# A change to a kernel

A Trainium2 kernel in Tile for eight cores. Each change is traced through the code before it is run; then its result is given, and at the end why.

## The inputs

From the reference program:

~~~python
D_MODEL = 1024
BATCH = 1
SEQ = 512
DEPTH = 2
DEC_BATCH = 1
DEC_SEQ = 256
PAST_LEN = 128
HEAD_DIM = 64
DIFF_HEADS = 4
DIFF_WIDTH = DIFF_HEADS * 2 * HEAD_DIM
RWKV_HEADS = 8
RWKV_WIDTH = RWKV_HEADS * HEAD_DIM
DECAY_LORA = 64
AAA_LORA = 64
GATE_LORA = 160
RWKV_GN_EPS = 64e-5
DIL_PAIRS = ((128, 1), (512, 4), (2048, 16))
DIL_HEADS_PER_GROUP = 4
DIL_WIDTH = len(DIL_PAIRS) * DIL_HEADS_PER_GROUP * HEAD_DIM
DIL_BLOCK = 128
Q_BLOCK = 128
FFN_HIDDEN = -(-8 * D_MODEL // (3 * 256)) * 256
ROPE_THETA = 10000.0
NORM_EPS = 1e-6
SUBLN_EPS = 1e-5
NEG_INF = -1e30
kernel_name = "hybrid_diffattn_rwkv7_dilated_encoder"
~~~

The reference program's inputs, by name, type and shape, before any split over the cores:

~~~text
x_prompt: bfloat16 [1, 512, 1024]
x_sample: bfloat16 [1, 256, 1024]
mix_pre0: bfloat16 [1024]
mix_post0: bfloat16 [1024]
w_in0: bfloat16 [1024, 3072]
lam_q1: bfloat16 [64]
lam_k1: bfloat16 [64]
lam_q2: bfloat16 [64]
lam_k2: bfloat16 [64]
subln_w: bfloat16 [128]
mu_r: bfloat16 [512]
mu_k: bfloat16 [512]
mu_v: bfloat16 [512]
mu_w: bfloat16 [1024]
mu_a: bfloat16 [1024]
mu_g: bfloat16 [1024]
w0_f: bfloat16 [512]
w1_f: bfloat16 [1024, 64]
w2_f: bfloat16 [64, 512]
w0_b: bfloat16 [512]
w1_b: bfloat16 [1024, 64]
w2_b: bfloat16 [64, 512]
a0_f: bfloat16 [512]
a1_f: bfloat16 [1024, 64]
a2_f: bfloat16 [64, 512]
a0_b: bfloat16 [512]
a1_b: bfloat16 [1024, 64]
a2_b: bfloat16 [64, 512]
g1: bfloat16 [1024, 160]
g2: bfloat16 [160, 512]
k_k: bfloat16 [512]
k_a: bfloat16 [512]
r_k: bfloat16 [8, 64]
lnx_w: bfloat16 [512]
lnx_b: bfloat16 [512]
w_out0: bfloat16 [1024, 1024]
ffn_pre0: bfloat16 [1024]
ffn_post0: bfloat16 [1024]
ffn_gate0: bfloat16 [1024, 2816]
ffn_up0: bfloat16 [1024, 2816]
ffn_down0: bfloat16 [2816, 1024]
mix_pre1: bfloat16 [1024]
mix_post1: bfloat16 [1024]
w_in1: bfloat16 [1024, 2304]
w_out1: bfloat16 [768, 1024]
ffn_pre1: bfloat16 [1024]
ffn_post1: bfloat16 [1024]
ffn_gate1: bfloat16 [1024, 2816]
ffn_up1: bfloat16 [1024, 2816]
ffn_down1: bfloat16 [2816, 1024]
~~~

## The kernel

This version passes the check below. Parts that the changes do not touch are left out, as marked.

~~~python
import math
import numpy as np
import ml_dtypes
import concourse.bass as bass
from concourse import mybir
BF = mybir.dt.bfloat16
F32 = mybir.dt.float32
I32 = mybir.dt.int32
AF = mybir.ActivationFunctionType
ALU = mybir.AluOpType
AX = mybir.AxisListType
G8 = [list(range(8))]
DBG = None
D = 1024
HID = 2816
NEG = -1e30
def input_shard_spec():
    e = ("core_a", "core_b", "hbm")
    spec = {k: (None, e) for k in ("w2_f", "w2_b", "a2_f", "a2_b", "g2")}
    for k in ("w0_f", "w0_b", "a0_f", "a0_b", "k_k", "k_a", "lnx_w", "lnx_b", "mu_r", "mu_k", "mu_v"):
        spec[k] = (e,)
    spec["r_k"] = (e, None)
    return spec
def _bf(a):
    return np.ascontiguousarray(np.asarray(a, dtype=np.float32).astype(ml_dtypes.bfloat16))
def _rope(pos, scale=1.0):
    half = 32
    inv = 10000.0 ** (-np.arange(half, dtype=np.float64) / half)
    ang = np.asarray(pos, dtype=np.float64)[None, :] * inv[:, None]
    c, s = np.cos(ang), np.sin(ang)
    cos = np.concatenate([c, c, c, c], 0) * scale
    sin = np.concatenate([-s, s, -s, s], 0) * scale
    return cos, sin
def _consts():
    I = np.arange(128)
# ... lines 36 to 60 left out
def _consts_e(e):
    own = np.concatenate([2 * np.arange(256) + e, 2 * np.arange(128) + e])
    oth = np.concatenate([2 * np.arange(256) + 1 - e, 2 * np.arange(128) + 1 - e])
    out = {}
    out["qcos"], out["qsin"] = _rope(own, 0.125)
    c, s = _rope(own)
    out["ocos"], out["osin"] = c, s
    out["xcos"], out["xsin"] = _rope(oth)
    c2, s2 = c.copy(), s.copy()
    c2[:64] *= 0.125; s2[:64] *= 0.125
    out["bcos"], out["bsin"] = c2, s2
    neg = lambda ok: np.where(ok, 0.0, NEG)
    tq = 2 * np.arange(256) + e
    to = 2 * np.arange(256) + 1 - e
    for qt in range(2):
        t = tq[qt * 128:(qt + 1) * 128][:, None]
# ... lines 77 to 86 left out
def _pack(d):
    off, o, parts = {}, 0, []
    for k, v in d.items():
        off[k] = (o, v.shape[1]); o += v.shape[1]; parts.append(v)
    return off, np.concatenate(parts, 1)
def kernel(tc, ins, outs):
    nc = tc.nc
    V, S, P, T = nc.vector, nc.scalar, nc.gpsimd, nc.tensor
    pid = nc.partition_id()
    par = pid & 1
# ... lines 97 to 107 left out
    NC_, NE_ = arrC.shape[1], a0.shape[1]
    from contextlib import ExitStack
    with ExitStack() as top:
        def pool(name, bufs=1, **kw):
            return tc.tile_pool(name=name, bufs=bufs, **kw)
        pC = top.enter_context(pool("pc"))
        pR = top.enter_context(pool("pr"))
        NR = 6
        pF = top.enter_context(pool("pf", bufs=NR))
        ps = top.enter_context(tc.tile_pool(name="ps", bufs=4, space=bass.MemoryType.PSUM))
        psb = top.enter_context(tc.tile_pool(name="psb", bufs=2, space=bass.MemoryType.PSUM))
        pso = top.enter_context(tc.tile_pool(name="pso", bufs=1, space=bass.MemoryType.PSUM))
        psy = top.enter_context(tc.tile_pool(name="psy", bufs=1, space=bass.MemoryType.PSUM))
        def bank(dt=F32):
            return ps.tile([128, 512] if dt == F32 else [128, 1024], dt, name="bk", tag="bk")
        def bank2(dt=F32):
            return psb.tile([128, 512] if dt == F32 else [128, 1024], dt, name="bk2", tag="bk2")
        def bank1(dt=F32):
            return pso.tile([128, 512] if dt == F32 else [128, 1024], dt, name="bk1", tag="bk1")
        def banky(dt=F32):
            return psy.tile([128, 512] if dt == F32 else [128, 1024], dt, name="bky", tag="bky")
        ring_n, pF2 = [0], [None]
        def slot(shape, name):
            n = int(np.prod(shape[1:]))
            i = ring_n[0]
            ring_n[0] += 1
            t_ = (pF if i % 8 < 6 else pF2[0]).tile([128, 6176], BF, name=name, tag="ring")
            v = t_[:, 0:n]
            if len(shape) == 3:
                v = v.rearrange("p (a b) -> p a b", a=shape[1])
            return v
        def dma(out, in_, eng=None):
            return (eng or nc.sync).dma_start(out=out, in_=in_)
        def gate(d, after):
            tc.add_manual_dep(d.ins, after.ins.name, mybir.DependencyInfo(mybir.DependencyClass.Sync, mybir.DependencyReason.DATA), reason="pace the weight stream")
        marks = {}
        stk = ExitStack()
        pS = stk.enter_context(pool("pst"))
        stA = ExitStack()
# ... lines 147 to 152 left out
        cst = pC.tile([128, NC_], BF, name="cst")
        dma(cst[:, 0:128], cC[:, 0:128], nc.scalar)
        C = {k: cst[:, o:o + n] for k, (o, n) in offC.items()}
        ident = C["ident"]
        EV = ["mix_pre0", "mu_w", "mu_a", "mu_g"]
        vec4 = pA.tile([128, 4, 8], BF, name="vec4")
# ... lines 159 to 161 left out
        Lw = pA.tile([128, 2, 8, 64], BF, name="Lw")
        La = pA.tile([128, 2, 8, 64], BF, name="La")
        Lg = pA.tile([128, 8, 160], BF, name="Lg")
# ... lines 165 to 173 left out
        HV = [("mu_r", "mu_k"), ("mu_v", "mu_v"), ("w0_f", "w0_b"), ("a0_f", "a0_b"), ("k_k", "k_k"), ("k_a", "k_a"),
              ("r_k", "r_k")]
        hvt = pA.tile([7, 128], BF, name="hvt")
# ... lines 177 to 187 left out
        w2 = pS.tile([128, 64], BF, name="w2")
        a2 = pS.tile([128, 64], BF, name="a2")
# ... lines 190 to 192 left out
        csq = pC.tile([128, 768], BF, name="csq")
        dma(csq[:], cQ[bass.ds(par, 1), :, :].rearrange("o p f -> (o p) f"))
        E = {k: csq[:, o:o + n] for k, (o, n) in offQ.items()}
        DV = ["mix_post0", "ffn_pre0", "ffn_post0", "mix_pre1", "mix_post1", "ffn_pre1", "ffn_post1"]
        def late_loads():
            g2a = pS.tile([128, 64], BF, name="g2a")
            g2b = pS.tile([32, 64], BF, name="g2b")
            dma(g2a[:], ins["g2"][0:128, :])
            dma(g2b[:], ins["g2"][128:160, :])
            lnxw = pS.tile([128, 64], BF, name="lnxw")
            lnxb = pS.tile([128, 64], BF, name="lnxb")
            dma(lnxw[:], ins["lnx_w"][:].unsqueeze(0).to_broadcast([128, 64]))
            dma(lnxb[:], ins["lnx_b"][:].unsqueeze(0).to_broadcast([128, 64]))
            subw = pS.tile([128, 128], BF, name="subw")
            dma(subw[:], ins["subln_w"][:].unsqueeze(0).to_broadcast([128, 128]))
            lamt = pS.tile([128, 4, 64], BF, name="lamt")
            for i, n in enumerate(("lam_q1", "lam_q2", "lam_k1", "lam_k2")):
                dma(lamt[:, i], ins[n][:].unsqueeze(0).to_broadcast([128, 64]))
            vt = pS.tile([56, 128], BF, name="vt")
            for i, n in enumerate(DV):
                dma(vt[8 * i:8 * i + 8, :], ins[n].rearrange("(k p) -> k p", k=8))
            xo_tok = pA.tile([96, 1024], BF, name="xo_tok")
# ... lines 215 to 221 left out
            vc = pC.tile([128, 56], F32, name="vc")
            V.tensor_copy(vc[:], pvt[:, 0:56])
            lp = pS.tile([128, 2, 64], F32, name="lp")
            P.tensor_tensor(out=lp[:], in0=lamt[:, 0:2], in1=lamt[:, 2:4], op=ALU.mult)
            l2 = pS.tile([128, 2], F32, name="l2")
            V.tensor_reduce(out=l2[:], in_=lp[:], axis=AX.X, op=ALU.add)
            S.activation(l2[:], l2[:], AF.Exp)
            lam = pC.tile([128, 1], F32, name="lam")
            V.scalar_tensor_tensor(out=lam[:], in0=l2[:, 0:1], scalar=0.2, in1=l2[:, 1:2], op0=ALU.add, op1=ALU.subtract)
            subs = pC.tile([128, 128], F32, name="subs")
            P.tensor_scalar(out=subs[:], in0=subw[:], scalar1=0.8, scalar2=None, op0=ALU.mult)
            wo_a = pR.tile([128, 4, 1024], BF, name="wo_a", tag="woa")
            wo_r = pR.tile([128, 4, 1024], BF, name="wo_r", tag="wob")
# ... lines 235 to 237 left out
        dcol = lambda n: vc[:, 8 * DV.index(n):8 * DV.index(n) + 8]
        def rsqrt(pl, v, shape, nm, low=None, **kw):
            y = pl.tile(shape, F32, name=nm + "y", **kw)
            u = pl.tile(shape, F32, name=nm + "u", **kw)
            yi = y[:].bitcast(I32)
            V.tensor_scalar(out=yi, in0=v.bitcast(I32), scalar1=-0.5, scalar2=float(0x5F3759DF), op0=ALU.mult, op1=ALU.add)
            for i in range(2):
                V.tensor_tensor(out=u[:], in0=y[:], in1=y[:], op=ALU.mult)
                V.scalar_tensor_tensor(out=u[:], in0=u[:], scalar=-0.5, in1=v, op0=ALU.mult, op1=ALU.mult)
                if i == 1 and low is not None:
                    V.scalar_tensor_tensor(out=low, in0=u[:], scalar=1.5, in1=y[:], op0=ALU.add, op1=ALU.mult)
                V.scalar_tensor_tensor(out=y[:], in0=u[:], scalar=1.5, in1=y[:], op0=ALU.add, op1=ALU.mult)
            return y
        ss = pA.tile([128, 6], F32, name="ss")
        sqj = pA.tile([128, 2, 1024], BF, name="sqj")
        xnT = slot([128, 8, 772], "xnT")
        for c0 in (0, 513, 771):
            P.memset(xnT[:, :, c0:c0 + (2 if c0 == 513 else 1)], 0.0)
        vec4f = pA.tile([128, 4, 8], F32, name="vec4f")
        P.tensor_copy(vec4f[:], vec4[:])
        for lo, hi_ in ((0, 4), (4, 6)):
# ... lines 259 to 264 left out
            vv = pA.tile([128, hi_ - lo], F32, name="vv%d" % lo)
# ... lines 266 to 283 left out
        for n, t_, sh in (("mu_w", Lw, [128, 2, 8, 64]), ("mu_a", La, [128, 2, 8, 64]), ("mu_g", Lg, [128, 8, 160])):
            ls = pA.tile(sh, BF, name="ls" + n)
# ... lines 286 to 292 left out
        cur = pA.tile([128, 8, 96], BF, name="cur")
        xx = pA.tile([128, 8, 96], BF, name="xx")
# ... lines 295 to 298 left out
        hv = pC.tile([128, 7], F32, name="hv")
        hcol = lambda i: hv[:, i:i + 1]
        dv = pC.tile([128, 16], F32, name="dv")
        rkv = pC.tile([128, 1], BF, name="rkv")
        rkraw = pA.tile([128, 772], BF, name="rkraw")
        vraw = pA.tile([64, 772], BF, name="vraw")
# ... lines 305 to 307 left out
        hid = pA.tile([128, 4, 96], BF, name="hid")
        hidall = pA.tile([128, 8, 4, 96], BF, name="hidall")
        P.memset(hid[:, 3], 0.0)
        mix = pA.tile([128, 768], BF, name="mix")
        vm = pA.tile([64, 2, 768], BF, name="vm")
        kst = pA.tile([128, 768], BF, name="kst")
        rst2 = pA.tile([128, 768], BF, name="rst2")
        kkr = pA.tile([128, 768], BF, name="kkr")
        sq = pA.tile([128, 768], BF, name="sq")
        vk = pS.tile([128, 12], F32, name="vk")
        kk = pA.tile([128, 768], BF, name="kk")
        rkb = pA.tile([128, 12], BF, name="rkb")
        rkT = pA.tile([12, 128], BF, name="rkT")
        lw = pA.tile([128, 768], F32, name="lw")
        ta = pA.tile([128, 768], BF, name="ta")
        cs = pA.tile([128, 768], F32, name="cs")
        eR = pA.tile([128, 12, 66], BF, name="eR")
        eB = pA.tile([128, 768], BF, name="eB")
        gC = pS.tile([128, 12], F32, name="gC")
        an = pA.tile([128, 768], BF, name="an", tag="rkraw")
        km = pA.tile([128, 768], BF, name="km")
        AR = pS.tile([128, 12, 2, 64], BF, name="AR")
        BT = pS.tile([128, 768], BF, name="BT")
        KT = pS.tile([128, 768], BF, name="KT")
        kTa = pS.tile([128, 768], BF, name="kTa")
        qTa = pS.tile([128, 384], BF, name="qTa")
        va = pS.tile([128, 6, 128], BF, name="va")
        Vt = pS.tile([128, 6, 64], BF, name="Vt")
        vmu = pS.tile([128, 12], F32, name="vmu")
        Vc = pS.tile([128, 12, 64], BF, name="Vc")
        P.memset(eR[:, :, 1:2], 1.0)
        full = slice(0, 128)
        def mm_p(b, Wt, wn, rows=128):
            for k in range(8):
                T.matmul(b[0:rows, 0:512], lhsT=Wt[:, k, 0:wn], rhs=xnT[:, k, 1:513], start=(k == 0), stop=(k == 7))
        def mm_s(b, Wt, wn, rows=128):
            for k in range(8):
                T.matmul(b[0:rows, 0:256], lhsT=Wt[:, k, 0:wn], rhs=xnT[:, k, 515:771], start=(k == 0), stop=(k == 7))
        sfts = {}
        def shift_a(raw, n, mc):
            sft = pA.tile([128, 770], BF, name="sft", bufs=2)
            sfts[mc] = sft
            V.tensor_tensor(out=sft[0:n], in0=raw[:, 0:770], in1=raw[:, 2:772], op=ALU.add)
            V.tensor_scalar(out=sft[0:n], in0=sft[0:n], scalar1=dv[0:n, 2 + mc:3 + mc], scalar2=None, op0=ALU.mult)
        def shift_b(raw, n, mc, dst):
            sft = sfts[mc]
            V.scalar_tensor_tensor(out=dst[:, 0:512], in0=raw[:, 1:513], scalar=dv[0:n, mc:mc + 1], in1=sft[0:n, 0:512], op0=ALU.mult, op1=ALU.add)
            V.scalar_tensor_tensor(out=dst[:, 512:768], in0=raw[:, 515:771], scalar=dv[0:n, mc:mc + 1], in1=sft[0:n, 514:770], op0=ALU.mult, op1=ALU.add)
        def lora2(wt, idx, b0, b1):
            hv_ = hidall[:, :, idx, :]
            marks[idx] = T.matmul(b0[0:64, 0:512], lhsT=wt[0:64, :], rhs=hv_[0:64, :, 0:64], start=True, stop=True)
            T.matmul(b0[64:128, 0:512], lhsT=wt[64:128, :], rhs=hv_[64:128, :, 63::-1], start=True, stop=True)
            T.matmul(b1[0:64, 0:256], lhsT=wt[0:64, :], rhs=hv_[0:64, :, 64:96], start=True, stop=True)
            for m in range(4):
                r0 = hv_[64:128, 2 * m + 1::-1, 95:63:-1] if m == 0 else hv_[64:128, 2 * m + 1:2 * m - 1:-1, 95:63:-1]
                T.matmul(b1[64:128, m * 64:m * 64 + 64], lhsT=wt[64:128, :], rhs=r0, start=True, stop=True)
        def va_mm(bv_, lo, ts):
            for t in ts:
                c0 = 1 + t * 128 if t < 4 else 515 + (t - 4) * 128
                for k in range(8):
                    T.matmul(bv_[:, (t - lo) * 128:(t - lo + 1) * 128], lhsT=xnT[:, k, c0:c0 + 128], rhs=W_va[:, k], start=(k == 0), stop=(k == 7))
        def rope(pl, src, n, cos, sin, dsts, nm, rm=None):
            raw = pl.tile([128, 512], BF, name="rpr", bufs=2)
# ... lines 371 to 376 left out
            t1 = pl.tile([128, 512], BF, name="rpa", bufs=2)
            t2 = pl.tile([128, 512], BF, name="rpb", bufs=1)
# ... lines 379 to 385 left out
        P.tensor_scalar(out=dv[:, 0:2], in0=hv[:, 0:2], scalar1=-1.0, scalar2=1.0, op0=ALU.mult, op1=ALU.add)
        P.tensor_scalar(out=dv[:, 2:6], in0=hv[:, 0:4], scalar1=0.5, scalar2=None, op0=ALU.mult)
        P.tensor_scalar(out=dv[:, 6:7], in0=hcol(5), scalar1=0.5, scalar2=None, op0=ALU.mult)
        P.tensor_scalar(out=dv[:, 7:8], in0=hcol(5), scalar1=-0.5, scalar2=1.0, op0=ALU.mult, op1=ALU.add)
        P.tensor_scalar(out=rkv[:], in0=hcol(6), scalar1=0.5, scalar2=None, op0=ALU.mult)
# ... lines 391 to 396 left out
        V.scalar_tensor_tensor(out=xx[:], in0=xx[:], scalar=0.5, in1=cur[:], op0=ALU.mult, op1=ALU.subtract)
# ... lines 398 to 404 left out
        for i, c0, cn in ((2, 0, 128), (3, 128, 32)):
# ... lines 406 to 412 left out
        V.tensor_scalar(out=hid[:, 2:4], in0=hid[:, 2:4], scalar1=0.5, scalar2=0.5, op0=ALU.mult, op1=ALU.add)
# ... lines 414 to 436 left out
        V.tensor_scalar(out=kkr[:], in0=kst[:], scalar1=hcol(4), scalar2=None, op0=ALU.mult)
        V.tensor_copy(vraw[:, 515:771], bv1[0:64, 0:256])
        V.tensor_copy(rst2[64:128], mix[0:64])
        V.tensor_scalar(out=vk[:], in0=pss[:, 0:12], scalar1=1e-24, scalar2=None, op0=ALU.max)
# ... lines 441 to 455 left out
        V.tensor_scalar(out=lw[:], in0=lw[:], scalar1=-ce, scalar2=-ce, op0=ALU.mult, op1=ALU.add)
        V.tensor_copy(rkT[:], prk[0:12, 0:128])
        V.tensor_tensor_scan(out=cs[:], data0=C["rst"], data1=lw[:], initial=0.0, op0=ALU.mult, op1=ALU.add)
        P.tensor_scalar(out=km[:], in0=ta[:], scalar1=dv[:, 6:7], scalar2=dv[:, 7:8], op0=ALU.mult, op1=ALU.add)
        P.tensor_tensor(out=km[:], in0=km[:], in1=kst[:], op=ALU.mult)
# ... lines 461 to 473 left out
        V.tensor_scalar(out=an[:], in0=ta[:], scalar1=-0.5, scalar2=-0.5, op0=ALU.mult, op1=ALU.add)
        V.tensor_tensor(out=an[:], in0=an[:], in1=kk[:], op=ALU.mult)
        V.tensor_tensor(out=AR[:, :, 0, :], in0=c12(kk[:]), in1=eR[:, :, 1:65], op=ALU.mult)
        P.tensor_tensor(out=AR[64:128, :, 1, :], in0=c12(rst2[64:128]), in1=eR[64:128, :, 65:1:-1], op=ALU.mult)
        V.tensor_tensor(out=AR[0:64, :, 1, :], in0=c12(mix[0:64]), in1=eR[0:64, :, 2:66], op=ALU.mult)
        V.tensor_tensor(out=BT[:], in0=an[:], in1=eB[:], op=ALU.mult)
        V.tensor_tensor(out=KT[:], in0=km[:], in1=eB[:], op=ALU.mult)
# ... lines 481 to 495 left out
        V.tensor_reduce(out=vmu[:], in_=pv12, axis=AX.X, op=ALU.add)
        V.tensor_scalar(out=vmu[:], in0=vmu[:], scalar1=1.0 / 64, scalar2=None, op0=ALU.mult)
        V.tensor_tensor(out=Vc[:], in0=pv12, in1=vmu[:].unsqueeze(2).to_broadcast([128, 12, 64]), op=ALU.subtract)
# ... lines 499 to 502 left out
        BP = pS.tile([128, 768], BF, name="BP")
        KP = pS.tile([128, 768], BF, name="KP")
        pr = pS.tile([128, 768], BF, name="prr")
        P.tensor_tensor(out=c12(BP[:]), in0=c12(BT[:]), in1=gbc, op=ALU.mult)
        P.tensor_tensor(out=c12(KP[:]), in0=c12(KT[:]), in1=gbc, op=ALU.mult)
        P.tensor_tensor(out=pr[0:64], in0=mix[0:64], in1=km[0:64], op=ALU.mult)
        P.tensor_tensor(out=c12(pr[64:128]), in0=c12(rst2[64:128]), in1=c12(km[64:128])[:, :, ::-1], op=ALU.mult)
        sgn = pS.tile([128, 2, 768], BF, name="sgn")
# ... lines 511 to 514 left out
        one1 = pC.tile([1, 1], F32, name="one1")
        P.memset(one1[:], 1.0)
        POST, PRE = ("mix_post0", "ffn_post0", "mix_post1"), ("ffn_pre0", "mix_pre1", "ffn_pre1")
        wpp = pC.tile([128, 3, 8], F32, name="wpp")
# ... lines 519 to 525 left out
        def next_xw(i):
            xw = pR.tile([128, 8, 96], BF, name="xw", tag="xw")
            P.tensor_tensor(out=xw[:], in0=xT[:], in1=bk8(dcol(PRE[i])), op=ALU.mult)
            return xw
        xT = pR.tile([128, 8, 96], F32, name="xT")
# ... lines 531 to 534 left out
        stA.close()
        pF2[0] = top.enter_context(pool("pf2", bufs=2, reuse_waits="tile", side="right"))
        xw0 = next_xw(0)
        pB = stk.enter_context(pool("pb", reuse_waits="tile"))
        GM = pB.tile([128, 12, 256], BF, name="GM")
        half = (slice(0, 64), slice(64, 128))
        W3 = [0, 4, 8]
        TT = [None] * 3
# ... lines 543 to 559 left out
        Tp = pB.tile([128, 12, 64], BF, name="Tp", tag="Tp")
        TTp = pB.tile([128, 12, 64], BF, name="TTp", tag="TTp")
# ... lines 562 to 564 left out
        V.tensor_tensor(out=TTp[:], in0=GM[:, :, 0:64], in1=b12(C["lt1"]), op=ALU.mult)
        TC = []
        for g in range(3):
            t_ = pB.tile([128, 2, 4, 64], BF, name="TC%d" % g, bufs=2)
# ... lines 569 to 571 left out
        NB = {}
        for b in (2, 4, 8, 16, 32):
            NB[b] = pB.tile([128, 12, 64], BF, name="NB", bufs=3)
            (V if b == 2 else P).tensor_tensor(out=NB[b][:], in0=GM[:, :, 0:64], in1=b12(C["lt%d" % b]), op=ALU.mult)
        M = pB.tile([128, 12, 128], BF, name="M")
        BK = pB.tile([128, 12, 128], BF, name="BK")
# ... lines 578 to 596 left out
        for b in (2, 4, 8, 16, 32):
            ws = []
            for g in range(3):
# ... lines 600 to 603 left out
                Wsb = pB.tile([128, 4, 64], BF, name="Wsb%d" % g)
                S.copy(Wsb[:], w_[:, 0:256].rearrange("p (a b) -> p a b", a=4))
                ws.append(Wsb)
            for g in range(3):
# ... lines 608 to 614 left out
                tn = pB.tile([128, 2, 4, 64], BF, name="TC%d" % g, bufs=2)
# ... lines 616 to 622 left out
        W1 = pB.tile([128, 12, 128], BF, name="W1")
# ... lines 624 to 629 left out
        dG = pB.tile([128, 12, 64], BF, name="dG")
        P.tensor_tensor(out=dG[:], in0=b12(C["eye"]), in1=gC[:].unsqueeze(2).to_broadcast([128, 12, 64]), op=ALU.mult)
        PT = pB.tile([128, 12, 64], BF, name="PT", tag="Tp")
        Q = pB.tile([128, 12, 64], BF, name="Q", tag="TTp")
        ZT = pB.tile([128, 12, 64], BF, name="ZT")
# ... lines 635 to 655 left out
        Sc = pB.tile([128, 12, 64], BF, name="Sc")
# ... lines 657 to 671 left out
        py = banky()
# ... lines 673 to 693 left out
        bn = pB.tile([128, 6], F32, name="bn")
        V.tensor_copy(bn[:], pbn[:, 0:6])
        bv = pB.tile([128, 6, 64], F32, name="bv")
        P.tensor_tensor(out=bv[:], in0=Vt[:], in1=b6(bn[:]), op=ALU.mult)
        P.tensor_tensor(out=bv[:], in0=bv[:], in1=l6(lnxb[:]), op=ALU.add)
        gw = pB.tile([128, 6, 64], F32, name="gw")
        S.copy(gw[:], r6(pg))
        P.tensor_tensor(out=bv[:], in0=bv[:], in1=gw[:], op=ALU.mult)
        P.tensor_tensor(out=gw[:], in0=gw[:], in1=l6(lnxw[:]), op=ALU.mult)
        ysq = pB.tile([128, 6, 64], F32, name="ysq")
        S.activation(ysq[:], r6(py), AF.Square)
        s2 = pB.tile([128, 6], F32, name="s2")
        V.tensor_reduce(out=s2[:], in_=ysq[:], axis=AX.X, op=ALU.add)
        V.tensor_tensor(out=gw[:], in0=gw[:], in1=r6(py), op=ALU.mult)
        V.tensor_scalar(out=s2[:], in0=s2[:], scalar1=1.0 / 64, scalar2=64e-5, op0=ALU.mult, op1=ALU.add)
        ry = rsqrt(pB, s2[:], [128, 6], "ry")
        ob = pB.tile([128, 6, 64], BF, name="ob")
# ... lines 711 to 717 left out
        sd1 = pB.tile([64, 8, 96], BF, name="sd1")
# ... lines 719 to 721 left out
        rc1 = pR.tile([64, 8, 96], BF, name="rc1")
# ... lines 723 to 726 left out
        ss3 = pS.tile([128, 3], F32, name="ss3")
        for qt in range(3):
            nk, k0 = (512, 0) if qt < 2 else (256, 512)
            pcs, lc = [], pS.tile([128, 2], F32, name="lc", bufs=2)
            nm_ = pS.tile([128, 2], F32, name="nm", bufs=2)
            for c in range(2):
# ... lines 733 to 736 left out
                p_ = pS.tile([128, 512], BF, name="pc%d" % c, bufs=2)
                S.activation(p_[:, 0:nk], sc[:, 0:nk], AF.Exp, bias=nm_[:, c:c + 1], accum_out=lc[:, c:c + 1])
                pcs.append(p_)
            rc = pS.tile([128, 2], F32, name="rcl", bufs=2)
# ... lines 741 to 743 left out
            pd = pS.tile([128, 512], BF, name="pd")
# ... lines 745 to 748 left out
            pdT = pS.tile([128, 512], BF, name="pdT")
# ... lines 750 to 752 left out
            junk = pS.tile([128, 128], F32, name="junk")
            S.activation(junk[:], o_ps[:, qt * 128:qt * 128 + 128], AF.Square, accum_out=ss3[:, qt:qt + 1])
        v3 = pS.tile([128, 3], F32, name="v3")
        V.tensor_scalar(out=v3[:], in0=ss3[:], scalar1=1.0 / 128, scalar2=1e-5, op0=ALU.mult, op1=ALU.add)
        r3 = rsqrt(pS, v3[:], [128, 3], "r3")
        oa = pS.tile([128, 3, 128], BF, name="oa")
# ... lines 759 to 762 left out
        sd2 = pS.tile([128, 8, 48], BF, name="sd2")
        V.tensor_copy(sd2[:, :, 0:32], poa[:, 0:256].rearrange("p (s i) -> p s i", s=8))
        V.tensor_copy(sd2[:, :, 32:48], poa[:, 256:384].rearrange("p (s i) -> p s i", s=8))
        rc2 = pR.tile([128, 8, 48], BF, name="rc2")
        if DBG:
            DBG(tc, "oa", oa[:])
        def a2a(dst, src):
            with tc.collective(replica_groups=G8, shared_outs=[dst], sems=1) as cc:
                (rv,) = cc.sems
                inc = cc.remote_dma_broadcast_einops(dst, src, remote_sem=rv, rearrange="R p S f -> S p R f")
                cc.wait_inc(rv, inc, acquire=[dst])
        a2a(rc2[:], sd2[:])
        a2a(rc1[:], sd1[:])
        stk.close()
        pD = top.enter_context(pool("pd2", reuse_waits="tile"))
        pL = top.enter_context(pool("pl", reuse_waits="tile"))
        ones = C["ones"]
        bk8 = lambda ap, n=8: ap.unsqueeze(2).to_broadcast([128, n, 96])
        bt8 = lambda ap, n=8: ap.unsqueeze(1).to_broadcast([128, n, 96])
        k4 = lambda ap: ap[:, 0:384].rearrange("p (k f) -> p k f", k=4)
        def stats(sqt, b, nm, low=None):
            for k in range(8):
                T.matmul(b[:, 0:96], lhsT=ones, rhs=sqt[:, k, :], start=(k == 0), stop=(k == 7))
            v = pD.tile([128, 96], F32, name=nm + "v")
            V.tensor_scalar(out=v[:], in0=b[:, 0:96], scalar1=1.0 / D, scalar2=1e-6, op0=ALU.mult, op1=ALU.add)
            return rsqrt(pD, v[:], [128, 96], nm, low=low)
        def post_stats(pm):
            sqt = pD.tile([128, 8, 96], BF, name="sqt")
            S.activation(sqt[:, 0:4], k4(pm[0]), AF.Square)
            S.activation(sqt[:, 4:8], k4(pm[1]), AF.Square)
            return sqt
        def scaled(pm, w, dst):
            for k in range(8):
                S.activation(dst[:, k], pm[k // 4][:, (k % 4) * 96:(k % 4) * 96 + 96], AF.Copy, scale=w[:, k:k + 1])
        def boundary(pm, i, xw, dst, warmers=0):
            sqt = post_stats(pm)
            mww = pD.tile([128, 8, 96], BF, name="mww")
            scaled(pm, wpp[:, i], mww)
            rb = pD.tile([128, 96], BF, name="rb")
            r = stats(sqt, bank1(), "ra", low=rb[:])
            if warmers:
                warm(warmers)
            V.tensor_tensor(out=mww[:], in0=mww[:], in1=bt8(rb[:]), op=ALU.mult)
            V.tensor_tensor(out=dst, in0=mww[:], in1=xw[:], op=ALU.add)
            mw = pD.tile([128, 8, 96], F32, name="mw")
            scaled(pm, dcol(POST[i]), mw)
            def rest():
                V.tensor_tensor(out=mw[:], in0=mw[:], in1=bt8(r[:]), op=ALU.mult)
                V.tensor_tensor(out=xT[:], in0=xT[:], in1=mw[:], op=ALU.add)
                sq2 = pD.tile([128, 8, 96], BF, name="sqt")
                S.activation(sq2[:], xT[:], AF.Square)
                return sq2
            return rest
        def warm(n):
            w_ = bank()
            for _ in range(n):
                T.matmul(w_[:, 0:512], lhsT=ones, rhs=C["m4a"], start=True, stop=True)
        NCH = HID // 256
        def load_chunk(layer, c):
            t_ = slot([128, 3, 2048], "chunk")
            gk = 1 if (layer, c) == (0, 0) else "ag" if layer and c > 1 else None
            for j, n in enumerate(("gate", "up", "down")):
                w_ = ins["ffn_%s%d" % (n, layer)].rearrange("(k p) f -> p k f", p=128)
                d_ = dma(t_[:, j].rearrange("p (k f) -> p k f", k=8 if j < 2 else 2), w_[:, c * 2:c * 2 + 2, :] if j == 2 else w_[:, :, c * 256:c * 256 + 256])
                if gk is not None:
                    gate(d_, marks[gk])
            return t_
        pre = {}
        def chunk(n):
            if n < 2 * NCH and n not in pre:
                pre[n] = load_chunk(n // NCH, n % NCH)
            return pre.get(n)
        def ffn(layer, xn, rest):
            gus, tiles, rest_r = {}, {}, []
            pmf = []
            def gate_up(c, mid=None):
                tiles[c] = t_ = chunk(layer * NCH + c)
                gv = t_[:, 0].rearrange("p (k f) -> p k f", k=8)
                uv = t_[:, 1].rearrange("p (k f) -> p k f", k=8)
                gus[c] = gu = bank()
                for a in range(4):
                    wv = gv if a < 2 else uv
                    if mid and a == mid[0]:
                        mid[1]()
                    for k in range(8):
                        T.matmul(gu[:, a * 96:a * 96 + 96], lhsT=wv[:, k, (a % 2) * 128:(a % 2) * 128 + 128], rhs=xn[:, k, :], start=(k == 0), stop=(k == 7))
            def down(c, hh):
                dv_ = tiles[c][:, 2].rearrange("p (k f) -> p k f", k=2)
                for hf in range(2):
                    for kk_ in range(2):
                        for dt in range(4 * hf, 4 * hf + 4):
                            T.matmul(pmf[hf][:, (dt % 4) * 96:(dt % 4) * 96 + 96], lhsT=dv_[:, kk_, dt * 128:dt * 128 + 128], rhs=hh[:, kk_ * 96:kk_ * 96 + 96],
                                     start=(c == 0 and kk_ == 0 and dt % 4 == 0), stop=(c == NCH - 1 and kk_ == 1 and dt % 4 == 3))
            gate_up(0)
            sq2 = rest()
            gate_up(1, (2, lambda: rest_r.append(stats(sq2, banky(), "rc"))))
            r2 = rest_r[0]
            gate_up(2)
            for c in range(NCH):
                if c > 0 and c + 2 < NCH:
                    gate_up(c + 2)
                gs = pD.tile([128, 4, 96], F32, name="gs", bufs=2)
                V.tensor_tensor(out=gs[:], in0=k4(gus[c]), in1=bt8(r2[:], 4), op=ALU.mult)
                g2 = gs[:, 0:2].rearrange("p a f -> p (a f)")
                u2 = gs[:, 2:4].rearrange("p a f -> p (a f)")
                th = pD.tile([128, 192], BF, name="th", bufs=2)
                S.activation(th[:], g2, AF.Tanh, scale=0.5)
                hh = pD.tile([128, 192], BF, name="hh", bufs=3)
                V.scalar_tensor_tensor(out=g2, in0=th[:], scalar=1.0, in1=g2, op0=ALU.add, op1=ALU.mult)
                V.scalar_tensor_tensor(out=hh[:], in0=g2, scalar=0.5, in1=u2, op0=ALU.mult, op1=ALU.mult)
                if c == 0:
                    pmf.extend([bank2(), bank2()])
                down(c, hh)
            return pmf
        rcp = pR.tile([128, 4, 96], BF, name="rcp")
        marks['a2a'] = V.tensor_copy(rcp[0:64], rc1[:, 0::2, :])
        S.copy(rcp[64:128], rc1[:, 1::2, :])
        pm = [bank2(), bank2()]
        for part in range(2):
            for dt in range(8):
# ... lines 883 to 887 left out
        cse = pL.tile([128, NE_], BF, name="cse")
# ... lines 889 to 891 left out
        W1t = pL.tile([128, 8, 576], BF, name="W1t")
# ... lines 893 to 896 left out
        w1a = pR.tile([128, 4, 1024], BF, name="w1a", tag="woa")
        w1b = pR.tile([128, 2, 1024], BF, name="w1b", tag="wob")
# ... lines 899 to 901 left out
        xn = pD.tile([128, 8, 96], BF, name="xn", bufs=2)
# ... lines 903 to 907 left out
        xn1 = pD.tile([128, 8, 96], BF, name="xn", bufs=2)
        stk = ExitStack()
        pE = stk.enter_context(pool("pe"))
        stA = ExitStack()
        pA = stA.enter_context(pool("pall"))
        all1 = pA.tile([128, 8, 8, 96], BF, name="all1")
        rall = pA.tile([128, 8, 96], F32, name="rall")
        rest = boundary(pm, 1, xw1, xn1[:])
        with tc.collective(replica_groups=G8, shared_outs=[all1[:]], sems=1) as cc:
            (rv,) = cc.sems
            inc = cc.remote_dma_broadcast_einops(all1[:], xn1[:], remote_sem=rv, repeat="R p k f -> S p R k f")
            cc.wait_inc(rv, inc, acquire=[all1[:]])
        r1n = stats(rest(), banky(), "rc")
        with tc.collective(replica_groups=G8, shared_outs=[rall[:]], sems=1) as cc:
            (rv,) = cc.sems
            inc = cc.remote_dma_broadcast_einops(rall[:], r1n[:], remote_sem=rv, repeat="R p f -> S p R f")
            cc.wait_inc(rv, inc, acquire=[rall[:]])
        xw2 = next_xw(2)
        xo = pE.tile([128, 8, 768], BF, name="xo")
        for o, pe in ((0, par), (384, 1 - par)):
            V.tensor_copy(xo[:, :, o:o + 256].rearrange("p k (r i) -> p k r i", r=8), all1[:, :, :, bass.ds(pe * 48, 32)].rearrange("p r k i -> p k r i"))
            S.copy(xo[:, :, o + 256:o + 384].rearrange("p k (r i) -> p k r i", r=8), all1[:, :, :, bass.ds(pe * 48 + 32, 16)].rearrange("p r k i -> p k r i"))
        ro = pE.tile([128, 768], F32, name="ro")
        for o, pe in ((0, par), (384, 1 - par)):
            V.tensor_copy(ro[:, o:o + 256].rearrange("p (r i) -> p r i", r=8), rall[:, :, bass.ds(pe * 48, 32)])
            V.tensor_copy(ro[:, o + 256:o + 384].rearrange("p (r i) -> p r i", r=8), rall[:, :, bass.ds(pe * 48 + 32, 16)])
        prt = banky()
        for i in range(6):
            T.matmul(prt[:, i:i + 1], lhsT=ro[0:1, i * 128:i * 128 + 128], rhs=one1[0:1, 0:1], start=True, stop=True)
        rtok = pE.tile([128, 6], F32, name="rtok")
        marks["ag"] = V.tensor_copy(rtok[:], prt[:, 0:6])
        stA.close()
        pX = pE
        pE = stk.enter_context(pool("pe2", reuse_waits="tile"))
        q01 = pE.tile([128, 384], BF, name="q01")
        k01 = pE.tile([128, 768], BF, name="k01")
        q2 = pE.tile([128, 384], BF, name="q2")[64:128]
        k2 = pE.tile([128, 384], BF, name="k2")[64:128]
        vo = pE.tile([128, 3, 192], BF, name="vo")
        vx = pE.tile([128, 3, 64], BF, name="vx")
        sched = tc.manual_schedule(engines=eng3)
        sched.__enter__()
        def proj1(c0, x0):
            b = bank()
            for k in range(8):
                T.matmul(b[:, 0:384], lhsT=W1t[:, k, c0:c0 + 128], rhs=xo[:, k, x0:x0 + 384], start=(k == 0), stop=(k == 7))
            raw = pX.tile([128, 384], BF, name="rpr", bufs=2)
            V.tensor_tensor(out=raw[:], in0=b[:, 0:384], in1=ro[:, x0:x0 + 384], op=ALU.mult)
            return raw
        def turn(raw, cos, sin, dsts):
            sw = bank2()
            T.matmul(sw[:, 0:384], lhsT=C["perm"], rhs=raw[:], start=True, stop=True)
            t1 = pX.tile([128, 384], BF, name="rpa", bufs=2)
            t2 = pX.tile([128, 384], BF, name="rpb", bufs=1)
            V.tensor_tensor(out=t1[:], in0=raw[:], in1=cos, op=ALU.mult)
            V.tensor_tensor(out=t2[:], in0=sw[:, 0:384], in1=sin, op=ALU.mult)
            for o, rows in dsts:
                V.tensor_tensor(out=o, in0=t1[rows], in1=t2[rows], op=ALU.add)
        def vproj(t):
            b = bank()
            for k in range(8):
                T.matmul(b[:, 0:192], lhsT=xo[:, k, t * 128:t * 128 + 128], rhs=W1t[:, k, 384:576], start=(k == 0), stop=(k == 7))
            for k in range(8):
                T.matmul(b[:, 192:256], lhsT=xo[:, k, 384 + t * 128:384 + t * 128 + 128], rhs=W1t[:, k, 384:448], start=(k == 0), stop=(k == 7))
            S.activation(vo[:, t], b[:, 0:192], AF.Copy, scale=rtok[:, t:t + 1])
            S.activation(vx[:, t], b[:, 192:256], AF.Copy, scale=rtok[:, 3 + t:4 + t])
        specs = [((0, 0), (E["qcos"], E["qsin"], [(q01[:], full)])),
                 ((128, 0), (E["ocos"], E["osin"], [(k01[:, 0:384], full)])),
                 ((256, 0), (E["bcos"], E["bsin"], [(q2, slice(0, 64)), (k2, slice(64, 128))])),
                 ((128, 384), (E["xcos"], E["xsin"], [(k01[:, 384:768], full)]))]
        raws = [proj1(*specs[0][0])]
        for i in range(1, 4):
            raws.append(proj1(*specs[i][0]))
            turn(raws[i - 1], *specs[i - 1][1])
        vproj(0)
        turn(raws[3], *specs[3][1])
        for t in range(1, 3):
            vproj(t)
        po34 = bank1(BF)
        po3, po4 = po34[:, 0:384], po34[:, 384:768]
        st_ = {}
        def scores(qt):
            qs = slice(qt * 128, qt * 128 + 128)
            lc = pE.tile([128, 2], F32, name="lc1", bufs=2)
            nm_ = pE.tile([128, 1], F32, name="nm1", bufs=2)
            nm2 = pE.tile([128, 2], F32, name="nm2", bufs=2)
            pb_ = pE.tile([128, 1024], BF, name="pb1", bufs=2)
# ... lines 995 to 1011 left out
        def attend(qt):
# ... lines 1013 to 1019 left out
            pT = pE.tile([128, 1024], BF, name="pT1", bufs=1)
# ... lines 1021 to 1025 left out
            rl = pE.tile([128, 1], F32, name="rl", bufs=2)
# ... lines 1027 to 1036 left out
            os_ = pE.tile([128, 192], BF, name="os1", bufs=2)
# ... lines 1038 to 1047 left out
        sd3 = pE.tile([128, 8, 48], BF, name="sd3")
        sd4 = pE.tile([64, 8, 48], BF, name="sd4")
        for dst, src, n in ((sd3, po3, 128), (sd4, po4, 64)):
# ... lines 1051 to 1053 left out
        rc3 = pE.tile([128, 8, 48], BF, name="rc3")
        rc4 = pE.tile([64, 8, 48], BF, name="rc4")
        a2a(rc3[:], sd3[:])
        a2a(rc4[:], sd4[:])
        rc4p = pE.tile([128, 2, 96], BF, name="rc4p")
        r4 = rc4[:].rearrange("p (m q e) f -> p m q (e f)", m=2, q=2)
        V.tensor_copy(rc4p[0:64], r4[:, :, 0])
        S.copy(rc4p[64:128], r4[:, :, 1])
        pm = [bank2(), bank2()]
        for part in range(2):
            for dt in range(8):
                o = pm[dt // 4][:, (dt % 4) * 96:(dt % 4) * 96 + 96]
                ds_ = slice(dt * 128, dt * 128 + 128)
                for h in range(2 if part else 4):
                    T.matmul(o, lhsT=(w1b if part else w1a)[:, h, ds_], rhs=(rc4p[:, h, :] if part else rc3[:, 2 * h:2 * h + 2, :]),
                             start=(part == 0 and h == 0 and dt % 4 == 0), stop=(part == 1 and h == 1 and dt % 4 == 3))
        xn2 = pD.tile([128, 8, 96], BF, name="xn", bufs=2)
        with tc.manual_schedule(engines=eng3):
            rest = boundary(pm, 2, xw2, xn2[:], 9)
            pm = ffn(1, xn2, rest)
        sqt = post_stats(pm)
        mw = pD.tile([128, 8, 96], F32, name="mw")
        scaled(pm, dcol("ffn_post1"), mw)
        r = stats(sqt, bank1(), "ra")
        xb = pD.tile([128, 8, 96], BF, name="xb")
        for h in range(2):
            hs = slice(4 * h, 4 * h + 4)
            V.tensor_tensor(out=mw[:, hs], in0=mw[:, hs], in1=bt8(r[:], 4), op=ALU.mult)
            V.tensor_tensor(out=xb[:, hs], in0=xT[:, hs], in1=mw[:, hs], op=ALU.add)
        pf = bank(BF)
        for k in range(8):
            T.transpose(pf[0:96, k * 128:k * 128 + 128], xb[:, k, :], ident)
        yt = pD.tile([96, 1024], BF, name="yt")
        S.copy(yt[:, 0:512], pf[0:96, 0:512])
        V.tensor_copy(yt[:, 512:1024], pf[0:96, 512:1024])
        stk.close()
        pG = top.enter_context(pool("pg"))
        fin = pG.tile([96, 8, 1024], BF, name="fin")
        with tc.collective(replica_groups=G8, shared_outs=[fin[:]], sems=1) as cc:
# ... lines 1093 to 1101 left out
~~~

## The check

Each version is built for the chip and then run in the instruction-level simulator with its race detector on. The run must end, and the outputs must be finite and agree with the reference within bounds. A version can fail by a data race, a semaphore race, a deadlock, NaN or inf, wrong values, a read of memory that it has not written, or a refusal by the build. The simulator fills memory that was never written with NaN and refuses most reads of bytes that still belong to an earlier tile. Tile gives a tile its slot at its first write; tiles of one tag take their slots in the order in which the code first writes them, while other ready work may be reordered; a deadlock over slots is found when the kernel is built.

## Change 1, to the kernel above

~~~diff
--- before.py
+++ after.py
@@ -64,8 +64,11 @@
     out = {}
     out["qcos"], out["qsin"] = _rope(own, 0.125)
     c, s = _rope(own)
+    w48 = lambda pos: np.concatenate([pos[:256].reshape(8, 32), pos[256:].reshape(8, 16)], 1).reshape(-1)
+    out["lcos"], out["lsin"] = _rope(w48(own), 0.125)
+    c, s = _rope(w48(own))
     out["ocos"], out["osin"] = c, s
-    out["xcos"], out["xsin"] = _rope(oth)
+    out["xcos"], out["xsin"] = _rope(w48(oth))
     c2, s2 = c.copy(), s.copy()
     c2[:64] *= 0.125; s2[:64] *= 0.125
     out["bcos"], out["bsin"] = c2, s2
@@ -809,6 +812,8 @@
             def rest():
                 V.tensor_tensor(out=mw[:], in0=mw[:], in1=bt8(r[:]), op=ALU.mult)
                 V.tensor_tensor(out=xT[:], in0=xT[:], in1=mw[:], op=ALU.add)
+                if i == 2:
+                    P.tensor_copy(xb[:], xT[:])
                 sq2 = pD.tile([128, 8, 96], BF, name="sqt")
                 S.activation(sq2[:], xT[:], AF.Square)
                 return sq2
@@ -820,7 +825,7 @@
         NCH = HID // 256
         def load_chunk(layer, c):
             t_ = slot([128, 3, 2048], "chunk")
-            gk = 1 if (layer, c) == (0, 0) else "ag" if layer and c > 1 else None
+            gk = 1 if (layer, c) == (0, 0) else "ag" if layer and 1 < c < 6 else "a2b" if layer and c >= 6 else None
             for j, n in enumerate(("gate", "up", "down")):
                 w_ = ins["ffn_%s%d" % (n, layer)].rearrange("(k p) f -> p k f", p=128)
                 d_ = dma(t_[:, j].rearrange("p (k f) -> p k f", k=8 if j < 2 else 2), w_[:, c * 2:c * 2 + 2, :] if j == 2 else w_[:, :, c * 256:c * 256 + 256])
@@ -832,7 +837,7 @@
             if n < 2 * NCH and n not in pre:
                 pre[n] = load_chunk(n // NCH, n % NCH)
             return pre.get(n)
-        def ffn(layer, xn, rest):
+        def ffn(layer, xn, rest, tokens=False):
             gus, tiles, rest_r = {}, {}, []
             pmf = []
             def gate_up(c, mid=None):
@@ -873,7 +878,14 @@
                 if c == 0:
                     pmf.extend([bank2(), bank2()])
                 down(c, hh)
+                if c == 4 and tokens:
+                    px = banky(BF)
+                    for k in range(8):
+                        T.transpose(px[0:96, k * 128:k * 128 + 128], xb[:, k, :], ident)
+                    V.tensor_copy(xtok[:], px[0:96, :])
             return pmf
+        xtok = pD.tile([96, 1024], BF, name="xtok")
+        xb = pD.tile([128, 8, 96], BF, name="xb")
         rcp = pR.tile([128, 4, 96], BF, name="rcp")
         marks['a2a'] = V.tensor_copy(rcp[0:64], rc1[:, 0::2, :])
         S.copy(rcp[64:128], rc1[:, 1::2, :])
@@ -918,27 +930,15 @@
             inc = cc.remote_dma_broadcast_einops(all1[:], xn1[:], remote_sem=rv, repeat="R p k f -> S p R k f")
             cc.wait_inc(rv, inc, acquire=[all1[:]])
         r1n = stats(rest(), banky(), "rc")
+        warm(8)
         with tc.collective(replica_groups=G8, shared_outs=[rall[:]], sems=1) as cc:
             (rv,) = cc.sems
             inc = cc.remote_dma_broadcast_einops(rall[:], r1n[:], remote_sem=rv, repeat="R p f -> S p R f")
             cc.wait_inc(rv, inc, acquire=[rall[:]])
         xw2 = next_xw(2)
-        xo = pE.tile([128, 8, 768], BF, name="xo")
-        for o, pe in ((0, par), (384, 1 - par)):
-            V.tensor_copy(xo[:, :, o:o + 256].rearrange("p k (r i) -> p k r i", r=8), all1[:, :, :, bass.ds(pe * 48, 32)].rearrange("p r k i -> p k r i"))
-            S.copy(xo[:, :, o + 256:o + 384].rearrange("p k (r i) -> p k r i", r=8), all1[:, :, :, bass.ds(pe * 48 + 32, 16)].rearrange("p r k i -> p k r i"))
-        ro = pE.tile([128, 768], F32, name="ro")
-        for o, pe in ((0, par), (384, 1 - par)):
-            V.tensor_copy(ro[:, o:o + 256].rearrange("p (r i) -> p r i", r=8), rall[:, :, bass.ds(pe * 48, 32)])
-            V.tensor_copy(ro[:, o + 256:o + 384].rearrange("p (r i) -> p r i", r=8), rall[:, :, bass.ds(pe * 48 + 32, 16)])
-        prt = banky()
-        for i in range(6):
-            T.matmul(prt[:, i:i + 1], lhsT=ro[0:1, i * 128:i * 128 + 128], rhs=one1[0:1, 0:1], start=True, stop=True)
+        pX = pE
+        pos_ = (par, 1 - par)
         rtok = pE.tile([128, 6], F32, name="rtok")
-        marks["ag"] = V.tensor_copy(rtok[:], prt[:, 0:6])
-        stA.close()
-        pX = pE
-        pE = stk.enter_context(pool("pe2", reuse_waits="tile"))
         q01 = pE.tile([128, 384], BF, name="q01")
         k01 = pE.tile([128, 768], BF, name="k01")
         q2 = pE.tile([128, 384], BF, name="q2")[64:128]
@@ -950,10 +950,12 @@
         def proj1(c0, x0):
             b = bank()
             for k in range(8):
-                T.matmul(b[:, 0:384], lhsT=W1t[:, k, c0:c0 + 128], rhs=xo[:, k, x0:x0 + 384], start=(k == 0), stop=(k == 7))
-            raw = pX.tile([128, 384], BF, name="rpr", bufs=2)
-            V.tensor_tensor(out=raw[:], in0=b[:, 0:384], in1=ro[:, x0:x0 + 384], op=ALU.mult)
-            return raw
+                T.matmul(b[:, 0:384], lhsT=W1t[:, k, c0:c0 + 128], rhs=all1[:, :, k, bass.ds(pos_[x0] * 48, 48)], start=(k == 0), stop=(k == 7))
+            def scale():
+                raw = pX.tile([128, 384], BF, name="rpr", bufs=2)
+                V.tensor_tensor(out=raw[:].rearrange("p (r j) -> p r j", r=8), in0=b[:, 0:384].rearrange("p (r j) -> p r j", r=8), in1=rall[:, :, bass.ds(pos_[x0] * 48, 48)], op=ALU.mult)
+                return raw
+            return scale
         def turn(raw, cos, sin, dsts):
             sw = bank2()
             T.matmul(sw[:, 0:384], lhsT=C["perm"], rhs=raw[:], start=True, stop=True)
@@ -962,25 +964,42 @@
             V.tensor_tensor(out=t1[:], in0=raw[:], in1=cos, op=ALU.mult)
             V.tensor_tensor(out=t2[:], in0=sw[:, 0:384], in1=sin, op=ALU.mult)
             for o, rows in dsts:
-                V.tensor_tensor(out=o, in0=t1[rows], in1=t2[rows], op=ALU.add)
+                for c0, c1, j0, j1 in ((0, 256, 0, 32), (256, 384, 32, 48)):
+                    V.tensor_tensor(out=o[:, c0:c1].rearrange("p (r j) -> p r j", r=8), in0=t1[rows].rearrange("p (r j) -> p r j", r=8)[:, :, j0:j1],
+                                    in1=t2[rows].rearrange("p (r j) -> p r j", r=8)[:, :, j0:j1], op=ALU.add)
+        def tok(src, t, pe, k=None):
+            r = slice(4 * t, 4 * t + 4) if t < 2 else slice(0, 8)
+            c = bass.ds(pe * 48, 32) if t < 2 else bass.ds(pe * 48 + 32, 16)
+            return src[:, r, c] if k is None else src[:, r, k, c]
         def vproj(t):
             b = bank()
             for k in range(8):
-                T.matmul(b[:, 0:192], lhsT=xo[:, k, t * 128:t * 128 + 128], rhs=W1t[:, k, 384:576], start=(k == 0), stop=(k == 7))
+                T.matmul(b[:, 0:192], lhsT=tok(all1, t, par, k), rhs=W1t[:, k, 384:576], start=(k == 0), stop=(k == 7))
             for k in range(8):
-                T.matmul(b[:, 192:256], lhsT=xo[:, k, 384 + t * 128:384 + t * 128 + 128], rhs=W1t[:, k, 384:448], start=(k == 0), stop=(k == 7))
+                T.matmul(b[:, 192:256], lhsT=tok(all1, t, 1 - par, k), rhs=W1t[:, k, 384:448], start=(k == 0), stop=(k == 7))
             S.activation(vo[:, t], b[:, 0:192], AF.Copy, scale=rtok[:, t:t + 1])
             S.activation(vx[:, t], b[:, 192:256], AF.Copy, scale=rtok[:, 3 + t:4 + t])
-        specs = [((0, 0), (E["qcos"], E["qsin"], [(q01[:], full)])),
+        specs = [((0, 0), (E["lcos"], E["lsin"], [(q01[:], full)])),
                  ((128, 0), (E["ocos"], E["osin"], [(k01[:, 0:384], full)])),
                  ((256, 0), (E["bcos"], E["bsin"], [(q2, slice(0, 64)), (k2, slice(64, 128))])),
-                 ((128, 384), (E["xcos"], E["xsin"], [(k01[:, 384:768], full)]))]
-        raws = [proj1(*specs[0][0])]
-        for i in range(1, 4):
-            raws.append(proj1(*specs[i][0]))
-            turn(raws[i - 1], *specs[i - 1][1])
+                 ((128, 1), (E["xcos"], E["xsin"], [(k01[:, 384:768], full)]))]
+        p0 = proj1(*specs[0][0])
+        p1 = proj1(*specs[1][0])
+        prt = banky()
+        for i in range(6):
+            T.matmul(prt[:, i:i + 1], lhsT=tok(rall, i % 3, pos_[i // 3])[0:1], rhs=one1[0:1, 0:1], start=True, stop=True)
+        r0 = p0()
+        marks["ag"] = V.tensor_copy(rtok[:], prt[:, 0:6])
+        r1 = p1()
+        turn(r0, *specs[0][1])
+        p2 = proj1(*specs[2][0])
+        turn(r1, *specs[1][1])
+        r2_ = p2()
+        p3 = proj1(*specs[3][0])
+        turn(r2_, *specs[2][1])
+        r3_ = p3()
         vproj(0)
-        turn(raws[3], *specs[3][1])
+        turn(r3_, *specs[3][1])
         for t in range(1, 3):
             vproj(t)
         po34 = bank1(BF)
@@ -1057,7 +1076,7 @@
         a2a(rc4[:], sd4[:])
         rc4p = pE.tile([128, 2, 96], BF, name="rc4p")
         r4 = rc4[:].rearrange("p (m q e) f -> p m q (e f)", m=2, q=2)
-        V.tensor_copy(rc4p[0:64], r4[:, :, 0])
+        marks["a2b"] = V.tensor_copy(rc4p[0:64], r4[:, :, 0])
         S.copy(rc4p[64:128], r4[:, :, 1])
         pm = [bank2(), bank2()]
         for part in range(2):
@@ -1070,22 +1089,24 @@
         xn2 = pD.tile([128, 8, 96], BF, name="xn", bufs=2)
         with tc.manual_schedule(engines=eng3):
             rest = boundary(pm, 2, xw2, xn2[:], 9)
-            pm = ffn(1, xn2, rest)
+            pm = ffn(1, xn2, rest, True)
         sqt = post_stats(pm)
-        mw = pD.tile([128, 8, 96], F32, name="mw")
-        scaled(pm, dcol("ffn_post1"), mw)
-        r = stats(sqt, bank1(), "ra")
-        xb = pD.tile([128, 8, 96], BF, name="xb")
+        mwb = pD.tile([128, 8, 96], BF, name="mwb")
         for h in range(2):
-            hs = slice(4 * h, 4 * h + 4)
-            V.tensor_tensor(out=mw[:, hs], in0=mw[:, hs], in1=bt8(r[:], 4), op=ALU.mult)
-            V.tensor_tensor(out=xb[:, hs], in0=xT[:, hs], in1=mw[:, hs], op=ALU.add)
+            V.tensor_tensor(out=mwb[:, 4 * h:4 * h + 4], in0=k4(pm[h]), in1=dcol("ffn_post1")[:, 4 * h:4 * h + 4].unsqueeze(2).to_broadcast([128, 4, 96]), op=ALU.mult)
+        bs = bank1()
+        for k in range(8):
+            T.matmul(bs[0:96, 0:1], lhsT=sqt[:, k, :], rhs=ones[:, 0:1], start=(k == 0), stop=(k == 7))
         pf = bank(BF)
         for k in range(8):
-            T.transpose(pf[0:96, k * 128:k * 128 + 128], xb[:, k, :], ident)
+            T.transpose(pf[0:96, k * 128:k * 128 + 128], mwb[:, k, :], ident)
+        vt_ = pD.tile([96, 1], F32, name="vt_")
+        V.tensor_scalar(out=vt_[:], in0=bs[0:96, 0:1], scalar1=1.0 / D, scalar2=1e-6, op0=ALU.mult, op1=ALU.add)
+        rt_ = rsqrt(pD, vt_[:], [96, 1], "rt")
         yt = pD.tile([96, 1024], BF, name="yt")
-        S.copy(yt[:, 0:512], pf[0:96, 0:512])
-        V.tensor_copy(yt[:, 512:1024], pf[0:96, 512:1024])
+        for h in range(2):
+            hs = slice(512 * h, 512 * h + 512)
+            V.scalar_tensor_tensor(out=yt[:, hs], in0=pf[0:96, hs], scalar=rt_[:], in1=xtok[:, hs], op0=ALU.mult, op1=ALU.add)
         stk.close()
         pG = top.enter_context(pool("pg"))
         fin = pG.tile([96, 8, 1024], BF, name="fin")
~~~

### Trace

1. The diff, in order.
 - `_consts_e`: `w48` reorders positions into 8 groups of 48; adds `lcos/lsin`; `ocos`, `xcos`, `bcos` take the new order; `qcos` stays.
 - `rest()`: for `i == 2`, GpSimd copies `xT` to `xb`.
 - `load_chunk`: layer 1, c >= 6 is gated on `"a2b"`.
 - `ffn`: with `tokens`, at c == 4 transposes `xb` into `banky`, then copies to `xtok`. Both tiles come from `pD`.
 - `warm(8)` after `r1n`.
 - `xo`, `ro`, `stA.close()` and pool `pe2` go; `rtok` stays in `pe`.
 - `proj1` reads `all1` directly and returns `scale`; `turn` reorders on its final add; `tok` slices for `vproj` and `prt`; the projections are re-sequenced.
 - `marks["a2b"]` on the `rc4p` copy.
 - Tail: `mwb`, `bs`, `pf`, `vt_`, `rt_`, `yt`.

2. Does the new column order agree from end to end? `all1` is `[p, R, k, f]`, with 96 tokens per core. `bass.ds(pos_[x0] * 48, 48)` gives [128, 8, 48], so 384 columns at r*48+j. `w48` builds 8x32 beside 8x16 and flattens, so column r*48+j holds `pos[32r+j]` for j < 32 and `pos[256+16r+j-32]` after. For r=0, j=0 this is pos[0]; for r=3, j=40, pos[312]; for r=7, j=47, pos[383]. `turn` writes columns 0:256 from j 0:32 and 256:384 from j 32:48, which is the old `xo` order. The masks and scores therefore see unchanged columns.

3. Is `x0` still an offset anywhere? The specs pass 0, 0, 0 and 1, and `x0` now only indexes `pos_`. The last spec selects `1 - par` and pairs with `xcos`. `bcos` copies the reassigned `c`, so it is also in w48 order. Layer 0's use of `qcos` lies in left-out lines, and its values are untouched. Whether an unseen layer 0 line uses `ocos` cannot be read. `csq` is 768 wide, exactly `qcos` plus `qsin`, which suggests the others live in `cse`; the packing is left out.

4. `tok`: t=0 takes r 0:4 x 32, t=1 takes r 4:8 x 32, t=2 takes r 0:8 x 16. Each is 128 tokens, in `xo`'s tile order. `prt` column i uses t = i%3 and parity `pos_[i//3]`, so columns 0-2 are own and 3-5 other, matching `rtok[:, t]` and `rtok[:, 3 + t]`. `[0:1]` keeps one partition against `one1[0:1]`.

5. Are the operands legal? A moving AP with two free dims against a flat output already appears as `rc3[:, 2 * h:2 * h + 2, :]`. The stationary AP [128, 4, 32] steps partitions only in dim 0; the Trainium skill describes an operand as one start address with step/count pairs, later dims running along the partition. Register starts are multiples of 16 elements, so alignment holds. In `scale`, only `b` is PSUM; `rall` is SBUF.

6. PSUM counts under the written order. `p0` and `p1` hold two of four `bk` banks until `rall` lands; the `warm` bank has no reader and frees after its matmuls. `prt` takes the single `bky` after the `"rc"` stats are read. `p2` opens a third `bk` at most. `bank2` holds `sw` for one or two turns. `rpr` has two slots: r0 and r1 fill them, `r2_` follows `turn(r0)`, `r3_` follows `turn(r1)`. VectorE's order r0, rtok, r1, turn(r0) waits on TensorE only for matmuls already ahead there. No cycle arises.

7. Are `xb` and `xtok` written before they are read? `xb = pD.tile` is bound before any `ffn` or later boundary call, so the closure resolves. `rest()` runs inside `ffn(1)` after `gate_up(0)`; the copy follows the VectorE add into `xT`, and Tile tracks that dependence. The transposes come after `down(4)`. `px` reuses `bky` after the `"rc"` stats are consumed. `V.tensor_copy(xtok[:], px[0:96, :])` fills all 1024 columns.

8. Gating. `marks["a2b"]` is traced before `ffn(1, xn2, rest, True)`, whose `gate_up` calls `chunk`. Could chunk 17 or later be requested earlier? The printed calls occur only in `gate_up`; a prefetch inside `attend` cannot be read. Does the wait loop back? `a2b` needs `rc4`, which comes from the second all-to-all and attention, none of which uses chunk 6. Chunk 6 is first consumed in layer 1's FFN, so the edge points forward.

9. Tail. `bs` column 0 sums `sqt[:, k, :]` over partitions and k through `ones[:, 0:1]`, giving per-token sums on 96 rows. `mwb` is `pm` times the weight; `pf` is its transpose; `yt = pf * rt_ + xtok`. That equals the old `xT + mw*r`, apart from bf16 rounding. The one PSUM input is `pf`; `rt_` is [96, 1] fp32. `bs` uses `bank1` and is read before the kernel ends.

10. Removed close. Without `stA.close()`, `all1` and `rall` stay allocated, which the new reads up to `vproj(2)` require. The 12288 + 3072 bytes kept equal those of the removed `xo` and `ro`, so the attention phase's peak is about flat; `lcos/lsin` add 1536 bytes, `xtok` 2048, `mwb` 1536.

11. Does the missing close break pool order? `stk.close()` now ends `pe` while the later-opened `pall` is still open, and no printed line closes it. The earlier pools on that side are closed in reverse order, and `pF2` uses `side="right"`. Whether the builder demands reverse order is not settled by any printed line, and the Trainium skill does not say. If `fin` were given `pall`'s bytes, the last `all1` read would lie far earlier and be tracked. The point stays a build risk, not a demonstrated failure.

12. Weighing. Indices, column orders, banks, ring slots and dependences close. The riskiest new access is the direct `all1` read by TensorE, closed by `cc.wait_inc(rv, inc, acquire=[all1[:]])` and by keeping the pool open. The remaining doubt is a build refusal over the pool never closed, or an unseen early prefetch lacking `marks["a2b"]`. The forecast is a pass, with refusal by the build as the main alternative.

Verdict before the run: it passes the check (chance of passing: 62 in 100).

### Result

The version was refused by the build.

~~~text
AssertionError: matmul: the stationary operand (lhsT) lowers to [[768, 1], [96, 4], [1, 32]], which must be a [K, M] pattern with exactly one free dimension (got 3 dims including the partition dim); slice or rearrange lhsT so its free dims merge (the compiler back end: "RHS AP can only have one free dimension")
~~~

## Why change 1 failed

Another version passed the same check. Against the failing version (the hunks that bear on the fault; 6 others are left out):

~~~diff
--- before.py
+++ after.py
@@ -950,10 +959,10 @@
         def proj1(c0, x0):
             b = bank()
             for k in range(8):
-                T.matmul(b[:, 0:384], lhsT=W1t[:, k, c0:c0 + 128], rhs=all1[:, :, k, bass.ds(pos_[x0] * 48, 48)], start=(k == 0), stop=(k == 7))
+                T.matmul(b[:, 0:384], lhsT=W1t[:, k, c0:c0 + 128], rhs=xo[:, k, x0:x0 + 384], start=(k == 0), stop=(k == 7))
             def scale():
                 raw = pX.tile([128, 384], BF, name="rpr", bufs=2)
-                V.tensor_tensor(out=raw[:].rearrange("p (r j) -> p r j", r=8), in0=b[:, 0:384].rearrange("p (r j) -> p r j", r=8), in1=rall[:, :, bass.ds(pos_[x0] * 48, 48)], op=ALU.mult)
+                V.tensor_tensor(out=raw[:], in0=b[:, 0:384], in1=ro[:, x0:x0 + 384], op=ALU.mult)
                 return raw
             return scale
         def turn(raw, cos, sin, dsts):
@@ -964,30 +973,24 @@
             V.tensor_tensor(out=t1[:], in0=raw[:], in1=cos, op=ALU.mult)
             V.tensor_tensor(out=t2[:], in0=sw[:, 0:384], in1=sin, op=ALU.mult)
             for o, rows in dsts:
-                for c0, c1, j0, j1 in ((0, 256, 0, 32), (256, 384, 32, 48)):
-                    V.tensor_tensor(out=o[:, c0:c1].rearrange("p (r j) -> p r j", r=8), in0=t1[rows].rearrange("p (r j) -> p r j", r=8)[:, :, j0:j1],
-                                    in1=t2[rows].rearrange("p (r j) -> p r j", r=8)[:, :, j0:j1], op=ALU.add)
-        def tok(src, t, pe, k=None):
-            r = slice(4 * t, 4 * t + 4) if t < 2 else slice(0, 8)
-            c = bass.ds(pe * 48, 32) if t < 2 else bass.ds(pe * 48 + 32, 16)
-            return src[:, r, c] if k is None else src[:, r, k, c]
+                V.tensor_tensor(out=o, in0=t1[rows], in1=t2[rows], op=ALU.add)
         def vproj(t):
             b = bank()
             for k in range(8):
-                T.matmul(b[:, 0:192], lhsT=tok(all1, t, par, k), rhs=W1t[:, k, 384:576], start=(k == 0), stop=(k == 7))
+                T.matmul(b[:, 0:192], lhsT=xo[:, k, t * 128:t * 128 + 128], rhs=W1t[:, k, 384:576], start=(k == 0), stop=(k == 7))
             for k in range(8):
-                T.matmul(b[:, 192:256], lhsT=tok(all1, t, 1 - par, k), rhs=W1t[:, k, 384:448], start=(k == 0), stop=(k == 7))
+                T.matmul(b[:, 192:256], lhsT=xo[:, k, 384 + t * 128:384 + t * 128 + 128], rhs=W1t[:, k, 384:448], start=(k == 0), stop=(k == 7))
             S.activation(vo[:, t], b[:, 0:192], AF.Copy, scale=rtok[:, t:t + 1])
             S.activation(vx[:, t], b[:, 192:256], AF.Copy, scale=rtok[:, 3 + t:4 + t])
-        specs = [((0, 0), (E["lcos"], E["lsin"], [(q01[:], full)])),
+        specs = [((0, 0), (E["qcos"], E["qsin"], [(q01[:], full)])),
                  ((128, 0), (E["ocos"], E["osin"], [(k01[:, 0:384], full)])),
                  ((256, 0), (E["bcos"], E["bsin"], [(q2, slice(0, 64)), (k2, slice(64, 128))])),
-                 ((128, 1), (E["xcos"], E["xsin"], [(k01[:, 384:768], full)]))]
+                 ((128, 384), (E["xcos"], E["xsin"], [(k01[:, 384:768], full)]))]
         p0 = proj1(*specs[0][0])
         p1 = proj1(*specs[1][0])
         prt = banky()
         for i in range(6):
-            T.matmul(prt[:, i:i + 1], lhsT=tok(rall, i % 3, pos_[i // 3])[0:1], rhs=one1[0:1, 0:1], start=True, stop=True)
+            T.matmul(prt[:, i:i + 1], lhsT=ro[0:1, i * 128:i * 128 + 128], rhs=one1[0:1, 0:1], start=True, stop=True)
         r0 = p0()
         marks["ag"] = V.tensor_copy(rtok[:], prt[:, 0:6])
         r1 = p1()
@@ -997,9 +1000,9 @@
         r2_ = p2()
         p3 = proj1(*specs[3][0])
         turn(r2_, *specs[2][1])
-        r3_ = p3()
+        raws = [p3()] * 4
         vproj(0)
-        turn(r3_, *specs[3][1])
+        turn(raws[3], *specs[3][1])
         for t in range(1, 3):
             vproj(t)
         po34 = bank1(BF)
~~~

The build stops at the stationary operand of a matmul. The rule comes from the message: `lhsT` must be a [K, M] pattern with exactly one free dimension.

The pattern `[[768, 1], [96, 4], [1, 32]]` has a partition dimension of count 1 with a row of 768 elements. Here `rall` is `[128, 8, 96]`, so its row is 8 × 96 = 768, while a row of `all1` is 8 × 8 × 96 = 6144. The operand is therefore `tok(rall, i % 3, pos_[i // 3])[0:1]` in the `prt` loop, at a t below 2: four ranks stepping 96, then 32 tokens stepping 1. The two free dimensions merge only if the outer step equals 32; it is 96. That loop is traced before `vproj(0)`, so it is refused first; likely at i = 0.

`vproj` has the same fault, not reached: `tok(all1, t, par, k)` steps 768 over ranks and 1 over tokens, for both parities.

The repair takes its tokens from `xo` and `ro` again (the hunk that fills them is not among those printed), and passes `ro[0:1, i * 128:i * 128 + 128]` and `xo[:, k, t * 128:t * 128 + 128]`, each one run of 128. That cures the operand. The moving operand was moved back to `xo` too, though the message does not name it.

On a chip. The build refuses this version, so no program exists and nothing reaches a chip.

The trace in hindsight. Step 5 went wrong. It asked the right question and wrote "The stationary AP [128, 4, 32] steps partitions only in dim 0", then closed on the general description of an operand as a start address with step/count pairs. That settles how partitions are addressed, not how many free dimensions `lhsT` may have. The precedent it quoted, `rc3[:, 2 * h:2 * h + 2, :]`, is a moving operand, and its two dimensions merge, since 2 rows of 48 are contiguous.

Every printed stationary slice in the passing kernel has one free run: `W1t[:, k, c0:c0 + 128]`, `ro[0:1, i * 128:i * 128 + 128]`, `xo[:, k, t * 128:t * 128 + 128]`. The removed `xo` and `ro` copies were what made the last two of those runs. Step 4 checked the token counts, their order and the one partition of `[0:1]`, but not how many free dimensions the slice keeps. Step 12 was then wrong to give the unclosed pool and an early prefetch as the whole remaining doubt, since the form of `lhsT` was still open.

The trace named a second doubt in step 11, the unclosed `pall`. The run did not report that point, and the printed hunks do not show whether the passing version closes it.

To carry over. When a change drops a gather copy and feeds a strided view straight to a matmul, write out the step/count pairs of `lhsT` and check that its free dimensions merge into one; a precedent on the moving side does not cover the stationary side.
